# A change to a kernel

A Trainium2 kernel in raw Bass. Each change is traced through the code before it is run; then its result is given, and at the end why.

## The inputs

From the reference program:

~~~python
D_MODEL = 1024
BATCH = 1
SEQ = 256
DEPTH = 2
DEC_BATCH = 1
DEC_SEQ = 64
PAST_LEN = 256
CHUNK = 64
D_PLE = 256
N_ATT = (DEPTH + 1) // 2
N_REC = DEPTH // 2
HEAD_DIM = 64
FOX_HEADS = 8
Q_BLOCK = 128
SWA_HEADS = 8
SWA_KV_HEADS = 2
SWA_GROUP = SWA_HEADS // SWA_KV_HEADS
WINDOW = 128
WINDOW_CHUNKS = WINDOW // CHUNK
ML_HEADS = 4
ML_QK = 128
ML_V = 256
D_FF = 4096
CONV_W = 3
EPS = 1e-6
NEG = -1e30
ATT_SIZES = (FOX_HEADS * HEAD_DIM, FOX_HEADS * HEAD_DIM, FOX_HEADS * HEAD_DIM, FOX_HEADS, SWA_HEADS * HEAD_DIM, SWA_KV_HEADS * HEAD_DIM, SWA_KV_HEADS * HEAD_DIM)
REC_SIZES = (ML_HEADS * ML_QK, ML_HEADS * ML_QK, ML_HEADS * ML_V, ML_HEADS, ML_HEADS, ML_HEADS * ML_V)
ATT_IN = 3 * FOX_HEADS * HEAD_DIM + FOX_HEADS + SWA_HEADS * HEAD_DIM + 2 * SWA_KV_HEADS * HEAD_DIM
REC_IN = 2 * ML_HEADS * ML_QK + 2 * ML_HEADS * ML_V + 2 * ML_HEADS
ATT_OUT = (FOX_HEADS + SWA_HEADS) * HEAD_DIM
REC_OUT = ML_HEADS * ML_V
~~~

The reference program's inputs, by name, type and shape:

~~~text
x_prompt: float32 [1, 256, 1024]
x_sample: float32 [1, 64, 1024]
p_prompt: float32 [2, 1, 256, 256]
p_sample: float32 [2, 1, 64, 256]
cache_fox_k: float32 [1, 1, 256, 8, 64]
cache_fox_v: float32 [1, 1, 256, 8, 64]
cache_fox_logf: float32 [1, 1, 256, 8]
cache_swa_k: float32 [1, 1, 128, 2, 64]
cache_swa_v: float32 [1, 1, 128, 2, 64]
state_mlstm_c: float32 [1, 1, 4, 128, 256]
state_mlstm_n: float32 [1, 1, 4, 128]
state_mlstm_m: float32 [1, 1, 4]
state_ffn_conv: float32 [2, 1, 2, 4096]
ln_mix_pre: float32 [2, 1024]
ln_mix_post: float32 [2, 1024]
ln_ffn_pre: float32 [2, 1024]
ln_ffn_post: float32 [2, 1024]
w_att_in: float32 [1, 1024, 2312]
fox_fb: float32 [1, 8]
swa_sink: float32 [1, 8]
w_att_out: float32 [1, 1024, 1024]
w_rec_in: float32 [1, 1024, 3080]
rec_ig_b: float32 [1, 4]
rec_fg_b: float32 [1, 4]
rec_norm: float32 [1, 1024]
w_rec_out: float32 [1, 1024, 1024]
w_ffn_up: float32 [2, 1024, 8192]
ffn_conv_w: float32 [2, 3, 4096]
ffn_conv_b: float32 [2, 4096]
w_ffn_down: float32 [2, 4096, 1024]
w_ple: float32 [2, 256, 1024]
w_ple_gate: float32 [2, 1024, 1024]
~~~

## The kernel

This version passes the check below. Parts that the changes do not touch are left out, as marked.

~~~python
from contextlib import ExitStack
import concourse.bass as bass
from concourse import mybir
ACT = mybir.ActivationFunctionType
ALU = mybir.AluOpType
F32 = mybir.dt.float32
F32R = mybir.dt.float32r
X = mybir.AxisListType.X
P = 128
D = 1024
KT = D // P
TP, TS = 256, 64
T = TP + TS
FF = 4096
FT = FF // P
PAST = 256
HD = 64
NH = 8
MH, DK, DV = 4, 128, 256
EPS = 1e-6
NEG = -1e30
R = 4
TOK = [(0, 128), (128, 128), (256, 64)]
TURNED = [(slice(0, P), slice(0, P)), (slice(P, TP), slice(0, P)), (slice(T - P, T), slice(TS, P))]
ATT_COLS = [2056, 2184] + [1544 + P * p for p in range(4)] + [512 * j + P * p for p in range(4) for j in range(3)]
REC_UNITS = ([("q", h) for h in range(4)] + [("k", h) for h in range(4)] + [("v", j) for j in range(4)] + [("og", 0), ("og", 1), ("v", 4), ("v", 5)]
             + [("og", 2), ("og", 3), ("v", 6), ("v", 7)] + [("og", j) for j in range(4, 8)])
REC_COLS = [{"q": 0, "k": 512, "v": 1024, "og": 2056}[kind] + P * j for kind, j in REC_UNITS]
REC_AT = {unit: i for i, unit in enumerate(REC_UNITS)}
UNITS, at = {}, 0
for l, n_in in ((0, len(ATT_COLS)), (1, len(REC_COLS))):
    for name, n in ((f"in{l}", n_in), (f"out{l}", 8), (f"ple_a{l}", 1), (f"up{l}", 2 * FT), (f"down{l}", FT), (f"ple_b{l}", 1), (f"gate{l}", 8)):
        UNITS[name] = at
        at += n
N_UNITS = at
AHEAD = 3
FIRST = 2
WARM = 16
K_ORDER = [4, 5, 6, 7, 0, 1, 2, 3]
def attention_events():
    e = [("u", 4), ("cache", 4), ("pe", 0), ("pe", 1), ("par", 0), ("u", 5),
         ("S", 0), ("pe", 2), ("pe", 3), ("vt", 0), ("norm", 0), ("u", 6), ("PT", 0), ("cache", 0),
         ("S", 1), ("cache", 1), ("par", 2), ("par", 3), ("u", 7), ("norm", 1), ("PV", 0), ("narrow", 0), ("cache", 2), ("cache", 3), ("o", 0), ("u", 8),
         ("PT", 1), ("S", 2), ("u", 9), ("norm", 2), ("PV", 1), ("vt", 1), ("lf", 0), ("o", 1), ("u", 10)]
    for s in range(2, 6):
        e += [("PT", s), ("S", s + 1)]
        e += [("u", 2 * s + 7), ("norm", s + 1)] if s < 5 else [("norm", s + 1), ("u", 2 * s + 7)]
        e += [("PV", s)] + ([("vt", s - 1)] if s > 2 else [])
        e += [("o", s)] + ([("u", 2 * s + 8)] if s < 5 else [])
    e += [("PT", 6), ("S", 7)]
    e += [("out", k) for k in range(4)] + [("norm", 7), ("PV", 6), ("o", 6), ("out", 4), ("out", 5), ("PT", 7), ("out", 6), ("PV", 7), ("o", 7)]
    return e
def attention_steps_of_vector():
    e = [step for step in attention_events() if step[0] != "norm"]
    behind = {0: ("pe", 3), 1: ("par", 3)}
    for s in range(8):
        e.insert(e.index(behind.get(s, ("S", s))) + 1, ("norm", s))
    return e
def recurrent_events():
    def units(*at):
        return [("unit", i) for i in at]
    e = units(0, 1) + [("stats",)] + units(2) + [("narrow",)] + units(3, 4, 5, 6) + [("rows",)] + units(7)
    e += [("spread", h) for h in range(MH)] + units(8) + [("W", 0), ("ktok", 0)] + units(9) + [("W", 1), ("ktok", 1)] + units(10) + [("vtok", 0)] + units(11)
    e += [("Y", 0)] + units(12) + [("scale", 0), ("vtok", 1), ("W", 2), ("ktok", 2)] + units(13) + [("Y", 1), ("Cs", 0)] + units(14)
    e += [("scale", 1), ("heads", 0)] + units(15) + [("W", 3), ("ktok", 3)] + units(16) + [("vtok", 2), ("Cs", 1)] + units(17) + [("Y", 2)] + units(18)
    e += [("scale", 2), ("heads", 1)] + units(19) + [("Cs", 2)] + units(20) + [("vtok", 3)] + units(21) + [("Y", 3)] + units(22) + [("scale", 3), ("heads", 2)]
    e += units(23) + [("Cs", 3)]
    return e + [("out", 0), ("out", 1), ("heads", 3)] + [("out", k) for k in range(2, 6)]
def group_order():
    o = [("par", 1)] + [("x", j) for j in range(KT)] + [("in0", i) for i in range(4)]
    for name, i in attention_events():
        if name == "u":
            o.append(("in0", i))
        elif name == "PT":
            o += [("pt_e", i), ("pt_o", i), ("pt_s", i)]
        elif name == "PV":
            o.append(("o", i))
        elif name == "narrow":
            o.append(("narrow0", 0))
        elif name in ("par", "cache", "vt", "pe", "lf"):
            o.append((name, i))
        elif (name, i) == ("out", 0):
            o += [("out0", 0), ("out0", 1)]
    for l in range(2):
        if l:
            for e in recurrent_events():
                if e[0] == "unit":
                    o.append(("in1", e[1]))
                elif e[0] == "narrow":
                    o.append(("narrow1", 0))
                elif e[0] in ("rows", "spread", "W", "ktok", "Cs"):
                    o.append((e[0], e[1] if len(e) > 1 else 0))
                elif e[0] in ("vtok", "heads"):
                    o += [(e[0], 2 * e[1]), (e[0], 2 * e[1] + 1)]
                elif e[0] == "Y":
                    o += [("Y", 3 * e[1] + t) for t in range(3)]
                elif e == ("out", 0):
                    o += [("out1", 0), ("out1", 1)]
        o += [(f"out{l}", i) for i in range(2, 8)]
        ple = [(f"ple{l}", i) for i in range(8)]
        o += [("Cp", h) for h in range(MH)] + ple[0:4] if l else [("kt", 0), ("kt", 1)] + ple[0:2] + [("kt", i) for i in range(2, 5)] + ple[2:4]
        o += [(f"up{l}", i) for i in range(2 * FT)]
        o += [(f"down{l}", 0), (f"cs{l}", 0)] + [(f"down{l}", i) for i in range(1, 8)] + ple[4:8]
        o += [(f"gate{l}", i) for i in range(8 if l == 0 else 7)]
    return o + [("y", 0), ("y", 1), ("y", 2), ("gate1", 7), ("y", 3), ("y", 4), ("y", 5), ("y_end", 0), ("y_end", 1)]
GROUPS = {key: n for n, key in enumerate(group_order())}
assert len(GROUPS) == len(group_order())
def group_banks():
    fixed = {("pt_e", 7): 4, ("pt_o", 7): 5, ("pt_s", 7): 6}
    fixed.update({("o", s): 7 for s in range(8)})
    fixed.update({("y_end", 0): 4, ("y_end", 1): 5})
    fixed.update({("x", j): b for j, b in enumerate((4, 5, 6, 7, 2, 3, 4, 6))})
    fixed.update({("par", 1): 3, ("in0", 4): 6, ("in0", 5): 7})
    fixed.update({(f"ple{l}", i): 4 + i for l in range(2) for i in (2, 3)})
    upper = ("rows", "spread", "W", "Y", "Cs")
    banks, turn, last, previous = [], [0, 0], {}, []
    for n, key in enumerate(group_order()):
        b = fixed.get(key)
        if b is None:
            k = int(key[0] in upper)
            b = 4 * k + turn[k] % 4
            turn[k] += 1
        banks.append(b)
        previous.append(last.get(b))
        last[b] = n
    return banks, previous
BANKS, PREVIOUS = group_banks()
NORMS = {f"{stage}{l}": 4 * l + i for l in range(2) for i, stage in enumerate(("mixpre", "mixpost", "ffnpre", "ffnpost"))}
DIRECT = 3
WHOLE = ("mixpre0", "mixpre1")
ADDED = {stage: range(DIRECT + 1 if stage.startswith("ffnpre") else 1, KT if stage in WHOLE else KT - 1) for stage in NORMS}
def added(stage, n):
    return sum(len(ADDED[s]) for s in NORMS if NORMS[s] < NORMS[stage]) + n
def eights(stage, j):
    return 8 * (NORMS[stage] // 2) + j + 1
def encoder_step(nc, I, O):
    ctx = ExitStack()
    with ctx:
        def sb(name, shape, dt=F32):
            return ctx.enter_context(nc.sbuf_tensor(name, shape, dt))
        made = {}
        def sem(name):
            if name not in made:
                made[name] = ctx.enter_context(nc.semaphore(name))
            return made[name]
        ARENA = 2 * FT * T * 4
# ... lines 147 to 149 left out
        FH = nc_at("hidden_hi", [P, FT, T], F32R, offset=base)
        FL = nc_at("hidden_lo", [P, FT, T], F32R, offset=base + FT * T * 4)
        scr0 = base + 8 * T * 4
        scr1 = base + FT * T * 4 + 24 * T * 4
        OH, OL = FH[:, 0:8, :], FL[:, 24:32, :]
        cursor = [scr0]
        def scratch(name, shape, dt=F32):
            n = 4
            for s in shape[1:]:
                n *= s
            a = cursor[0]
            cursor[0] += (n + 31) // 32 * 32
            assert cursor[0] <= scr1, (name, cursor[0] - scr1)
            return nc_at(name, shape, dt, offset=a)
# ... lines 164 to 196 left out
        QB = scratch("QB", [P, 8, P])
        MFox = scratch("MFox", [P, 384])
        MSwa = scratch("MSwa", [P, 256])
        MS = scratch("MS", [P, T])
# ... lines 201 to 214 left out
        MT = scratch("MT", [P, 448])
        C = scratch("C", [P, MH, DV + 1])
        Y = scratch("Y", [P, 2, 3, DV])
        wide = scratch("wide", [P, KT, 100], F32R)
        NM = scratch("NM", [P, T], F32R)
        selM = scratch("selM", [P, MH], F32R)
        G = scratch("G", [P, T])
# ... lines 222 to 226 left out
        xT = sb("xT", [P, KT, T])
# ... lines 228 to 244 left out
        PC = sb("PC", [P, 2, P])
        NC = sb("NC", [P, 2, P])
# ... lines 247 to 254 left out
        ident = sb("ident", [P, P])
        ones = sb("ones", [P, P])
# ... lines 257 to 262 left out
        bank = [ctx.enter_context(nc.psum_tensor(f"bank{i}", [P, 512], F32)) for i in range(8)]
# ... lines 264 to 266 left out
        def gid(name, i=0):
            return GROUPS[name, i]
        def gbank(g):
            return bank[BANKS[g]]
        def done(g):
            return bank_done[BANKS[g]]
        READ = {}
        def read_by(name, signal, n, earlier=0):
            for i in range(n):
                READ[gid(name, i)] = (signal, earlier + i + 1)
# ... lines 277 to 315 left out
        def bank_free(eng, g):
            if PREVIOUS[g] is not None:
                name, value = READ[PREVIOUS[g]]
                eng.wait_ge(sem(name), value)
        def bank_full(eng, g, it=0):
            signal, value = FULL[g]
            eng.wait_ge(signal, value + it)
        def y_columns(half):
            return slice(0, 512) if half == 0 else slice(512, 896)
        def x_added(eng, stage, j):
            eng.wait_ge(sem("x_vector"), KT * (NORMS[stage] // 2) + j + 1)
        def add_squares(eng, ops, stage):
            base = ADDED[stage][0] - 1
            for n, j in enumerate(ADDED[stage]):
                eng.wait_ge(sem("sq"), 8 * NORMS[stage] + j + 1)
                if n:
                    eng.wait_ge(sem("sq_added"), added(stage, n))
                ops.tensor_tensor(sqb[:, base, :], sqb[:, base, :], sqb[:, j, :], ALU.add).then_inc(sem("sq_added"), 1)
        def pieces(s):
            n = T if s > 3 else P + TS
            return [(4, 0, 0, P), (4, P, P, TP), (5, 0, 384, P), (5, P, 384 + P, TP), (6, 0, 768, n)]
        block = ctx.enter_context(nc.Block())
        @block.sync
        def _(sp):
# ... lines 340 to 342 left out
            def col_unit(w, c):
                return w[:, c:c + P].rearrange("(k p) c -> p k c", p=P)
            def load(u, src):
                if u >= R:
                    sp.wait_ge(lo_ready, u - R + 1)
                dst = raw[:, u % R, :].rearrange("p (k c) -> p k c", k=src.shape[1])
                sp.dma_start(dst, src).then_inc(raw_landed[u % R], 16)
# ... lines 350 to 363 left out
            def bias_loads():
                sp.dma_start(kcache[:], I["cache_fox_k"][0, 0].rearrange("(t p) h d -> p t (h d)", p=P)).then_inc(ld_cache, 16)
                sp.dma_start(bcol[:, 0:1], I["fox_fb"].rearrange("a h -> h a"), allow_slow_non_contiguous=True).then_inc(sem("ld_bias"), 16)
                sp.dma_start(bcol[0:4, 1:2], I["rec_ig_b"].rearrange("a h -> h a"), allow_slow_non_contiguous=True).then_inc(sem("ld_bias"), 16)
                sp.dma_start(bcol[0:4, 2:3], I["rec_fg_b"].rearrange("a h -> h a"), allow_slow_non_contiguous=True).then_inc(sem("ld_bias"), 16)
                sp.dma_start(bcol[0:4, 3:4], I["state_mlstm_m"][0].rearrange("a h -> h a"), allow_slow_non_contiguous=True).then_inc(sem("ld_bias"), 16)
            def value_loads():
                sp.dma_start(vcache[:], I["cache_fox_v"][0, 0].rearrange("(t p) h d -> p t (h d)", p=P)).then_inc(ld_cache, 16)
                sp.dma_start(clf[:], I["cache_fox_logf"][0, 0].rearrange("(t p) h -> p t h", p=P)).then_inc(ld_cache, 16)
            def parameter_loads():
                sp.dma_start(prow[0:96, 1, :], I["ffn_conv_w"][1].rearrange("t (j c) -> (t j) c", c=P)).then_inc(par, 16)
                sp.dma_start(prow[96:128, 1, :], I["ffn_conv_b"][1].rearrange("(j c) -> j c", c=P)).then_inc(par, 16)
                sp.dma_start(nrow[0:64, 1, :], I["state_ffn_conv"][1, 0].rearrange("r (j c) -> (r j) c", c=P)).then_inc(par, 16)
                for i, nm in enumerate(("ln_mix_pre", "ln_mix_post", "ln_ffn_pre", "ln_ffn_post")):
                    sp.dma_start(nrow[64 + 8 * i:72 + 8 * i, 1, :], I[nm][1].rearrange("(j c) -> j c", c=P)).then_inc(par, 16)
                sp.dma_start(nrow[96:104, 1, :], I["rec_norm"][0].rearrange("(j c) -> j c", c=P)).then_inc(par, 16)
            beside = {R: first_loads, 6: bias_loads, 7: value_loads, 8: parameter_loads}
            for l in range(2):
# ... lines 382 to 420 left out
        def _(pool):
# ... lines 422 to 424 left out
            def link(ins):
                n[0] += 1
                ins.then_inc(ch, 1)
                pool.wait_ge(ch, n[0])
# ... lines 429 to 434 left out
            link(g.memset(cst[:, 1:2], 1.0))
            g.memset(ones[:], 1.0).then_inc(sem("const"), 1)
            link(g.memset(MFox[:], 0.0))
            link(g.affine_select(out=MFox[:, 256:384], in_=MFox[:, 256:384], compare_op=ALU.is_ge, fill=NEG, base=0,
# ... lines 439 to 451 left out
            pool.wait_ge(sem("const2"), 1)
            pool.wait_ge(sem("x_even"), KT // 2)
            pool.wait_ge(sem("x_odd"), KT // 2)
            g.memset(PTs[0:TS, P:3 * P], 0.0).then_inc(sem("PT_zero"), 1)
            st = sem("stored")
            n_st = [0]
            def store(dst, src, short_rows=False):
                pool.dma_start(dst, src, allow_slow_non_contiguous=short_rows).then_inc(st, 16)
                n_st[0] += 1
            for l in range(2):
                if l == 0:
                    def spread_queries(s):
                        pool.wait_ge(sem("in_read0"), 3 + s if s < 4 else 7 + 3 * (s - 4))
                        tile = 4 + s if s < 4 else s - 4
                        g.tensor_copy(QB[0:64, s, 0:64], mix[0:64, tile, TP:T]).then_inc(sem("queries"), 1)
                        g.tensor_copy(QB[64:128, s, 64:128], mix[64:128, tile, TP:T]).then_inc(sem("queries"), 1)
# ... lines 468 to 487 left out
                else:
# ... lines 489 to 493 left out
                    pool.dma_start(C[:, :, DV:DV + 1], I["state_mlstm_n"][0, 0].rearrange("h (k a) -> k h a", a=1),
                                   allow_slow_non_contiguous=True).then_inc(sem("ld_state"), 16)
                    pool.dma_start(m0[:], I["state_mlstm_m"][0].to_broadcast([P, MH])).then_inc(sem("ld_state"), 16)
                    g.memset(NM[:].bitcast(F32), 0.0)
# ... lines 498 to 542 left out
                def ffn_round(it):
                    for s in range(2):
                        pool.wait_ge(sem(f"gelu{l}"), it * 2 + (s + 1))
                        pool.wait_ge(sem(f"us{l}"), it * 2 + (s + 1))
                        g.tensor_tensor(fb[:, s, 0:TP], cv[:, s, 0:TP], us[:, s, 0:TP], ALU.mult)
                        g.tensor_tensor(fb[:, s, TP:T], cv[:, s, TP + 2:T + 2], us[:, s, TP:T], ALU.mult)
                        tail = gp[:, s, 192:324].rearrange("p (b r) -> p b r", b=2)[:, :, 64:66]
                        dst = cs[:, :, bass.ds(it * 2 + s, 1)].rearrange("p (b r) j -> p b (r j)", b=2)
                        g.tensor_copy(dst, tail).then_inc(sem(f"f{l}"), 1)
# ... lines 552 to 562 left out
        def _(pe):
            mmul = nc.tensor.matmul
            trans = nc.tensor.transpose
            def block3(u, k, out, rh, rl, first, last, end):
                a, b = wh[:, u % R, k * P:(k + 1) * P], wl[:, u % R, k * P:(k + 1) * P]
                mmul(out, a, rh[:, k, :], start=first, stop=False)
                mmul(out, a, rl[:, k, :], start=False, stop=False)
                m = mmul(out, b, rh[:, k, :], start=False, stop=last)
                if end:
                    m.then_inc(unit_used, 1)
            def unit(u, out, rh, rl, first=True, last=True, hook=None, it=0, ks=range(8)):
                if 0 in ks:
                    pe.wait_ge(lo_ready, it + (u + 1))
                for k in ks:
                    if hook:
                        hook(k)
                    block3(u, k, out, rh, rl, first and k == 0, last and k == 7, k == 7)
# ... lines 580 to 596 left out
            def prenorm_waits(stage):
                return [lambda k: pe.wait_ge(sem("h_hi"), eights(stage, k)), lambda k: pe.wait_ge(sem("h_lo"), eights(stage, k))]
            def tile_sums(j, first, last=False):
                for t, c in enumerate((0, P, T - P)):
                    m = mmul(bank[4][:, t:t + 1], sqb[:, j, c:c + P], ones[:, 0:1], start=first and t == 0, stop=last, skip_group_check=True)
                if last:
                    m.then_inc(sem("sq_sum"), 1)
            def stats(stage):
                base = ADDED[stage][0] - 1
                pe.wait_ge(sem("sq_added"), added(stage, len(ADDED[stage])))
                tile_sums(base, base == 0, stage in WHOLE)
                if stage not in WHOLE:
                    pe.wait_ge(sem("sq"), 8 * NORMS[stage] + KT)
                    tile_sums(KT - 1, False, True)
            def spread_rms(stage):
                pe.wait_ge(sem("rcol"), NORMS[stage] + 1)
                for t, (t0, n) in enumerate(TOK):
                    m = mmul(bank[5][:, t0:t0 + n], rcol[:, t:t + 1].to_broadcast([P, P]), ident[:, P - n:P], start=True, stop=True)
                m.then_inc(sem("rms_rows"), 1)
            def rms_at(stage, at):
                return lambda k: spread_rms(stage) if k == at else None
            def turn_rows(gi, n_rows, src, col):
                for t in range(3):
                    m = trans(gbank(gi)[:, t * P:(t + 1) * P], src(t)[:, col * P:(col + 1) * P], ident[:])
                m.then_inc(done(gi), 1)
# ... lines 622 to 624 left out
            def parameters(i):
                l, rows = i // 2, (prow, nrow)[i % 2]
                n = (P, 96 + 8 * l)[i % 2]
                gi = gid("par", i)
                bank_free(pe, gi)
                trans(gbank(gi)[:, 0:n], rows[0:n, l, :], ident[0:n, 0:n]).then_inc(done(gi), 1)
            for i in range(WARM):
                mmul(bank[7][:, 0:P], ones[:], ident[:], start=True, stop=True)
# ... lines 633 to 635 left out
            def turn_x(j):
                gi = gid("x", j)
                bank_free(pe, gi)
                turn_rows(gi, T, lambda t: xtok[:, t, :], j)
            def first_units():
                out = [gbank(gid("in0", i))[:, 0:T] for i in range(FIRST)]
                def hi_hi(i, k):
                    if k == 0:
                        bank_free(pe, gid("in0", i))
                        pe.wait_ge(hi_ready, i + 1)
                    pe.wait_ge(sem("h_hi"), k + 1)
                    mmul(out[i], wh[:, i, k * P:(k + 1) * P], hH[:, k, :], start=k == 0, stop=False)
                def lo_hi(i, k):
                    if k == 0:
                        pe.wait_ge(lo_ready, i + 1)
                    mmul(out[i], wl[:, i, k * P:(k + 1) * P], hH[:, k, :], start=False, stop=False)
                def hi_lo(i, k):
                    pe.wait_ge(sem("h_lo"), k + 1)
                    m = mmul(out[i], wh[:, i, k * P:(k + 1) * P], hL[:, k, :], start=False, stop=k == 7)
                    if k == 7:
                        m.then_inc(unit_used, 1)
                for j in range(6):
                    turn_x(j)
                for i in range(2):
                    mmul(out[1][:, 0:P], ones[:], ident[:], start=True, stop=True)
                turn_x(6)
                turn_x(7)
                for k in range(3):
                    hi_hi(0, k)
                for k in range(3):
                    lo_hi(0, k)
                hi_hi(0, 3)
                lo_hi(0, 3)
                hi_lo(0, 0)
                hi_lo(0, 1)
                for k in range(4):
                    hi_hi(1, k)
                hi_lo(1, 0)
                hi_lo(1, 1)
                for k in (2, 3):
                    for i in range(FIRST):
                        hi_lo(i, k)
                for k in (4, 5):
                    hi_hi(0, k)
                    lo_hi(0, k)
                    hi_hi(1, k)
                for k in range(6):
                    lo_hi(1, k)
                for k in (6, 7):
                    for i in range(FIRST):
                        hi_hi(i, k)
                        lo_hi(i, k)
                for k in range(4, 8):
                    for i in range(FIRST):
                        hi_lo(i, k)
            def narrow(l):
                gi = gid(f"narrow{l}", 0)
                bank_free(pe, gi)
# ... lines 694 to 703 left out
            def in_unit(l, i, hook=None, ks=range(8)):
                gi = gid(f"in{l}", i)
                if 0 in ks:
                    bank_free(pe, gi)
                unit(UNITS[f"in{l}"] + i, gbank(gi)[:, 0:T], hH, hL, hook=hook, ks=ks)
            def out_block(l, i, at):
                gi, u = gid(f"out{l}", i), UNITS[f"out{l}"] + i
                pe.wait_ge(sem(f"o_lo{l}"), at + 1)
                if at == 0:
                    bank_free(pe, gi)
                    pe.wait_ge(lo_ready, u + 1)
                block3(u, K_ORDER[at] if l == 0 else at, gbank(gi)[:, 0:T], OH, OL, at == 0, at == 7, at == 7)
            def out_blocks(l, at):
                for i in range(2):
                    out_block(l, i, at)
            def input_attention():
                first_units()
                in_unit(0, 2)
                def norm_steps(k):
                    if k == 3:
                        stats("mixpre0")
                    elif k == 6:
                        spread_rms("mixpre0")
                in_unit(0, 3, norm_steps)
                for name, i in attention_events():
                    if name == "u":
                        in_unit(0, i)
                    elif name == "par":
                        if i == 0:
                            pe.wait_ge(sem("ld_par0"), 16 * 2)
                        if i == 2:
                            pe.wait_ge(sem("ld_par1"), 16 * 8)
                        parameters(i)
                    elif name == "pe":
                        if i == 0:
                            pe.wait_ge(sem("ld_pe"), 64)
                        gi = gid("pe", i)
                        bank_free(pe, gi)
                        turn_rows(gi, T, lambda t: petok[:, i // 2, t, :], i % 2)
                    elif name == "cache":
                        turn_cache(i)
                    elif name == "narrow":
                        narrow(0)
                    elif name == "lf":
                        turn_forget()
                    elif name == "vt":
                        turn_tok(name, i)
                    elif name == "S":
                        scores(i)
                    elif name == "PT":
                        turn_weights(i)
                    elif name == "PV":
                        values(i)
                    elif name == "out":
                        out_blocks(0, i)
                for at in range(7):
                    out_block(0, 2, at)
                out_blocks(0, 7)
                out_block(0, 2, 7)
            def turn_cache(j):
                gi = gid("cache", j)
                bank_free(pe, gi)
                if j == 4:
                    pe.wait_ge(sem("ld_band"), 16 * 3)
                else:
                    pe.wait_ge(sem("ld_cache"), 16 * 3)
                for t in range(2 if j < 4 else 1):
                    m = trans(gbank(gi)[:, t * P:(t + 1) * P], kcache[:, t, j * P:(j + 1) * P] if j < 4 else kcs[:], ident[:])
                m.then_inc(done(gi), 1)
            def turn_forget():
                gi = gid("lf")
                bank_free(pe, gi)
                pe.wait_ge(sem("lf_ready"), 1)
                for t, (t0, n) in enumerate(TOK):
                    trans(gbank(gi)[0:n, t * 8:t * 8 + 8], lfz[0][:, t0:t0 + n], ident[0:8, 0:8])
                for t in range(2):
                    m = trans(gbank(gi)[0:8, 64 + t * P:64 + (t + 1) * P], clf[:, t, :], ident[:])
                m.then_inc(done(gi), 1)
            def turn_tok(name, i):
                gi = gid(name, i)
                bank_free(pe, gi)
                src = (sqb[:, 4, :] if i == 0 else sqb[:, i - 1, :]) if name == "vt" else (kplain[:] if i == 0 else kT[:, i - 1, :])
                pe.wait_ge(sem("in_read0"), (2 if i == 0 else 9 + 3 * (i - 1)) if name == "vt" else (1 if i == 0 else 8 + 3 * (i - 1)))
                for t, (tokens, _) in enumerate(TURNED):
                    m = trans(gbank(gi)[:, t * P:(t + 1) * P], src[:, tokens], ident[:])
                m.then_inc(done(gi), 1)
            def scores(s):
# ... lines 791 to 825 left out
                mmul(bank[6][:, 0:w], QB[:, s, :], kc, start=not fox, stop=True, skip_group_check=True)
                mmul(bank[6][:, w:w + TS], QB[:, s, :], k[:, TP:T], start=False, stop=True, skip_group_check=True).then_inc(sem("s_done"), 1)
            def turn_weights(s):
                b = s % 2
# ... lines 830 to 840 left out
                for i in range(n):
                    trans(gbank(gi)[:, i * P:(i + 1) * P], S_sb[:, b, 768 + i * P:768 + (i + 1) * P], ident[:])
                trans(gbank(gi)[:, n * P:(n + 1) * P], S_sb[:, b, 768 + n * P - 64:768 + n * P + 64], ident[:]).then_inc(done(gi), 1)
            def values(s):
                fox, p = s > 3, s % 4
# ... lines 846 to 851 left out
                V = Vtok if fox else Stok
# ... lines 853 to 870 left out
            def prompt_state(h):
                gi = gid("Cp", h)
                bank_free(pe, gi)
                pe.wait_ge(sem("Kg"), MH)
                pe.wait_ge(sem("vtok_read"), 8)
                for t in range(2):
                    m = mmul(gbank(gi)[:, 0:DV + 1], Kg[:, h, t, :], Vaug[:, h, t, :], start=t == 0, stop=t == 1)
                m.then_inc(done(gi), 1)
            def input_recurrent():
                for e in recurrent_events():
# ... lines 881 to 899 left out
                    elif name == "spread":
# ... lines 901 to 904 left out
                        pe.wait_ge(sem("sel_M"), 1)
                        mmul(gbank(gi)[:, 0:T], selM[:, h:h + 1].to_broadcast([P, P]), NM[:], start=True, stop=True).then_inc(done(gi), 1)
                    elif name == "W":
                        h = a[0]
# ... lines 909 to 913 left out
                        mmul(b[:, TP:TP + P], k[:, P:TP], q[:, P:TP], start=True, stop=True)
                        mmul(b[:, 384:448], k[:, T - P:T], q[:, TP:T], start=True, stop=True).then_inc(done(gi), 1)
                    elif name == "ktok":
                        h = a[0]
# ... lines 918 to 938 left out
                        pe.wait_ge(sem("P"), h + 1)
# ... lines 940 to 951 left out
                    elif name == "Cs":
# ... lines 953 to 955 left out
                        pe.wait_ge(sem("Kg"), h + 1)
                        mmul(gbank(gi)[:, 0:DV + 1], Kg[:, h, 2, :], Vaug[:, h, 2, :], start=True, stop=True).then_inc(done(gi), 1)
                    elif name == "heads":
                        h = a[0]
# ... lines 960 to 966 left out
            for l in range(2):
# ... lines 968 to 1023 left out
                for i in range(8):
# ... lines 1025 to 1029 left out
                    if i == 0:
                        gi = gid(f"cs{l}", 0)
                        bank_free(pe, gi)
                        trans(gbank(gi)[:, 0:P], cs[:].rearrange("p a j -> p (a j)"), ident[:]).then_inc(done(gi), 1)
                stats(f"ffnpost{l}")
                ple_blocks(4, 5)
# ... lines 1036 to 1040 left out
                def turn_y(half):
                    tiles = range(4 * half, 4 + 3 * half)
                    for t, (t0, n) in enumerate(TOK):
                        gi = gid("y", 3 * half + t)
                        bank_free(pe, gi)
                        pe.wait_ge(sem("x_out1"), tiles[-1] + 1)
                        for i, j in enumerate(tiles):
                            m = trans(gbank(gi)[0:n, i * P:(i + 1) * P], xT[:, j, t0:t0 + n], ident[:])
                        m.then_inc(done(gi), 1)
                def turn_last_tile():
                    pe.wait_ge(sem("x_out1"), 8)
                    for gi, tokens in ((gid("y_end", 0), TOK[:2]), (gid("y_end", 1), TOK[2:])):
                        bank_free(pe, gi)
                        for t, (t0, n) in enumerate(tokens):
                            m = trans(gbank(gi)[0:n, t * P:(t + 1) * P], xT[:, 7, t0:t0 + n], ident[:])
                        m.then_inc(done(gi), 1)
# ... lines 1057 to 1066 left out
        def _(act):
            A = nc.scalar.activation
            for i, nm in enumerate(("ln_mix_pre", "ln_mix_post", "ln_ffn_pre", "ln_ffn_post")):
                act.dma_start(nrow[64 + 8 * i:72 + 8 * i, 0, :], I[nm][0].rearrange("(j c) -> j c", c=P)).then_inc(sem("ld_norms0"), 16)
            act.dma_start(nrow[0:64, 0, :], I["state_ffn_conv"][0, 0].rearrange("r (j c) -> (r j) c", c=P)).then_inc(sem("ld_norms0"), 16)
            def hi(u, it=None):
                if it is None:
                    if u >= N_UNITS:
                        return
                    act.wait_ge(raw_landed[u % R], 16 * (u // R + 1))
                    if u >= R:
                        act.wait_ge(unit_used, u - R + 1)
                else:
                    act.wait_ge(raw_landed[u % R], it * 16 + 16 * (u // R + 1))
                    act.wait_ge(unit_used, it * 4 + (u - R + 1))
                A(wh[:, u % R, :], raw[:, u % R, :], ACT.Copy).then_inc(hi_ready, 1)
            def root(stage):
                act.wait_ge(sem("sq_sum"), NORMS[stage] + 1)
                A(ms[:], bank[4][:, 0:3], ACT.Sqrt, scale=1.0 / D, bias=cst[:, 5:6]).then_inc(sem("root"), 1)
            def table(function):
                A(mark[:], mark[:], function)
            def prenorm(l, j, col):
                A(hH[:, j, :], xT[:, j, :], ACT.Copy, scale=NC[:, l, col + j:col + j + 1]).then_inc(sem("h_hi"), 1)
                A(sqb[:, j, :], xT[:, j, :], ACT.Square).then_inc(sem("sq"), 1)
            def tok_copy(name, i):
                gi = gid(name, i)
                b = gbank(gi)
                bank_full(act, gi)
                dst, c = (Stok, P if name == "vt" else 0) if i == 0 else ((Vtok if name == "vt" else Ktok), (i - 1) * P)
                t = 1 if (name, i) == ("kt", 0) else 0
                A(dst[:, t:3, c:c + P], b[:, t * P:3 * P].rearrange("p (t c) -> p t c", c=P), ACT.Copy).then_inc(sem(f"{name}_read"), 1)
            def weights(s):
                b = s % 2
                for i, (_, _, c, w) in enumerate(pieces(s)):
                    act.wait_ge(sem("s_moved"), 5 * s + i + 1)
                    A(S_sb[:, b, c:c + w], S_sb[:, b, c:c + w], ACT.Exp, scale=-1.0, bias=nmax[:, b, i:i + 1],
                      accum_out=aden[:, b, i:i + 1]).then_inc(sem("s_exp"), 1)
                if s < 4:
                    act.wait_ge(sem("sink_in"), s + 1)
                    A(es[:, b, :], dm[:, b, :], ACT.Exp).then_inc(sem("sink_exp"), 1)
            def pt_copy(s):
                gi = gid("pt_e", s)
                bank_full(act, gi)
                if s:
                    act.wait_ge(done(gid("o", s - 1)), s)
                A(PTe[:], gbank(gi)[:, 0:384], ACT.Copy).then_inc(sem("pt_e"), 1)
                gi = gid("pt_s", s)
                bank_full(act, gi)
                n = 2 if s > 3 else 1
                A(PTs[:, 0:n * P], gbank(gi)[:, 0:n * P], ACT.Copy)
                A(PTs[TS:P, n * P:(n + 1) * P], gbank(gi)[TS:P, n * P:(n + 1) * P], ACT.Copy).then_inc(sem("pt_s"), 1)
            def o_hi(s):
                gi = gid("o", s)
                bank_full(act, gi)
                A(OH[:, K_ORDER[s], :], gbank(gi)[:, 0:T], ACT.Copy).then_inc(sem("o_hi0"), 1)
            def input_attention():
                act.wait_ge(sem("const"), 1)
                table(ACT.Sqrt)
                hi(0)
                act.wait_ge(sem("par_in"), 1)
                for j in range(KT):
                    gi = gid("x", j)
                    if j % 2:
                        bank_full(act, gi)
                        x_tile = gbank(gi)[:, 0:T]
                    else:
                        act.wait_ge(sem("x_even"), j // 2 + 1)
                        x_tile = xT[:, j, :]
                    A(hH[:, j, :], x_tile, ACT.Copy, scale=NC[:, 0, 64 + j:65 + j]).then_inc(sem("h_hi"), 1)
                    if j == 3:
                        hi(1)
                hi(2)
                hi(3)
                for j in range(1, KT, 2):
                    act.wait_ge(sem("h_lo"), j + 1)
                    A(xT[:, j, :], gbank(gid("x", j))[:, 0:T], ACT.Copy).then_inc(sem("x_odd"), 1)
                for j in range(KT):
                    if j % 2:
                        act.wait_ge(sem("x_odd"), j // 2 + 1)
                    A(sqb[:, j, :], xT[:, j, :], ACT.Square).then_inc(sem("sq"), 1)
                hi(4)
                root("mixpre0")
                table(ACT.Exp)
# ... lines 1150 to 1190 left out
            def input_recurrent():
# ... lines 1192 to 1196 left out
                A(selM[0:4, :], ident[0:4, 0:4], ACT.Copy)
                A(selM[32:36, :], ident[0:4, 0:4], ACT.Copy).then_inc(sem("sel_M"), 1)
                for e in recurrent_events():
                    name, a = e[0], e[1:]
# ... lines 1201 to 1269 left out
            for l in range(2):
# ... lines 1271 to 1284 left out
                def prompt_state(h):
                    gi = gid("Cp", h)
                    bank_full(act, gi)
                    A(Cp[:, h, :], gbank(gi)[:, 0:DV + 1], ACT.Copy).then_inc(sem("Cp"), 1)
                def ple_copy(i):
                    gi = gid(f"ple{l}", i)
                    bank_full(act, gi)
                    A(ple_a[:, i, :] if i < 2 else sqb[:, i, :], gbank(gi)[:, 0:T], ACT.Copy).then_inc(sem("ple_sb"), 1)
# ... lines 1293 to 1339 left out
                for i in range(8):
                    for q in range(4):
                        if q == 3:
                            gi = gid(f"down{l}", i)
                            bank_full(act, gi)
                            A(sqb[:, i, :], gbank(gi)[:, 0:T], ACT.Square).then_inc(sem("sq"), 1)
                            A(mix[:, i, :], gbank(gi)[:, 0:T], ACT.Copy, scale=NC[:, l, 88 + i:89 + i]).then_inc(sem("ffn_mixed"), 1)
                            if i == 7:
                                root(f"ffnpost{l}")
                        hi(u0 + 4 * i + q + R)
                    if i == 6:
                        table(ACT.Sqrt)
                def x_hi(i):
                    x_added(act, f"ffnpost{l}", i)
                    A(OH[:, i, :], xT[:, i, :], ACT.Copy).then_inc(sem("xs_hi"), 1)
                for i in range(4, 7):
                    ple_copy(i)
                x_hi(0)
                ple_copy(7)
                hi(UNITS[f"ple_b{l}"] + R)
                for i in range(1, 8):
                    x_hi(i)
                table(ACT.Sigmoid)
                for i in range(8):
                    gi = gid(f"gate{l}", i)
                    bank_full(act, gi)
                    if i >= 2:
                        act.wait_ge(sem(f"x_out{l}"), i - 1)
                    A(sgb[:, i % 2, :], gbank(gi)[:, 0:T], ACT.Sigmoid).then_inc(sem("sigm"), 1)
                    hi(UNITS[f"gate{l}"] + i + R)
                    if l == 0 and i:
                        act.wait_ge(sem("x_out0"), i)
                        prenorm(1, i - 1, 64)
                    if l == 1 and i >= 6:
                        c = y_columns(i - 6)
                        for t, (_, n) in enumerate(TOK):
                            gi = gid("y", 3 * (i - 6) + t)
                            bank_full(act, gi)
# ... lines 1378 to 1391 left out
        def _(dve):
            V = nc.vector
            def lo(u, it=None):
                if it is None:
                    if u >= N_UNITS:
                        return
                    dve.wait_ge(hi_ready, u + 1)
                else:
                    dve.wait_ge(hi_ready, it * 4 + (u + 1))
                V.tensor_tensor(wl[:, u % R, :], raw[:, u % R, :], wh[:, u % R, :].bitcast(F32), ALU.subtract).then_inc(lo_ready, 1)
            def prenorm_lo(stage, l, j, col):
                dve.wait_ge(sem("h_hi"), eights(stage, j))
                V.scalar_tensor_tensor(out=hL[:, j, :], in0=xT[:, j, :], scalar=NC[:, l, col + j:col + j + 1],
                                       in1=hH[:, j, :].bitcast(F32), op0=ALU.mult, op1=ALU.subtract).then_inc(sem("h_lo"), 1)
            def inverse_root(stage):
                dve.wait_ge(sem("root"), NORMS[stage] + 1)
                V.reciprocal(rcol[:], ms[:]).then_inc(sem("rcol"), 1)
            def rms_rows(stage):
                dve.wait_ge(sem("rms_rows"), NORMS[stage] + 1)
                V.tensor_copy(rstd[:], bank[5][:, 0:T]).then_inc(sem("rstd"), 1)
                dve.wait_ge(sem("rstd"), NORMS[stage] // 2 + 1)
            def postnorm(stage, low, lag, between):
# ... lines 1414 to 1417 left out
                for j in range(KT):
                    V.tensor_tensor(mix[:, j, :], mix[:, j, :], bank[5][:, 0:T], ALU.mult).then_inc(sem("post_vector"), 1)
                    dve.wait_ge(sem("post_vector"), k0 + j + 1)
                    V.tensor_tensor(xT[:, j, :], xT[:, j, :], mix[:, j, :], ALU.add).then_inc(sem("x_vector"), 1)
                    if j + 1 in between and j + 1 < KT:
                        lo(between[j + 1])
# ... lines 1424 to 1427 left out
                lo(between[KT])
            def scaled(l, i, dst, rows=slice(0, P), factor=None, src_rows=None, last=True, name=None):
                sr = src_rows or rows
                src = gbank(gid(name or f"in{l}", i))[sr, 0:T]
                if factor is None:
                    ins = V.tensor_tensor(dst, src, rstd[sr, :], ALU.mult)
                else:
                    ins = V.scalar_tensor_tensor(out=dst, in0=src, scalar=factor, in1=rstd[sr, :], op0=ALU.mult, op1=ALU.mult)
                if last:
                    ins.then_inc(sem(f"in_read{l}"), 1)
                return ins
# ... lines 1439 to 1481 left out
            def normalise(s):
                b = s % 2
                dve.wait_ge(sem("s_exp"), 5 * s + 5)
                if s < 4:
                    dve.wait_ge(sem("sink_exp"), s + 1)
                    V.tensor_tensor(aden[:, b, :], aden[:, b, :], es[:, b, :], ALU.add).then_inc(sem("a_inv"), 1)
                    dve.wait_ge(sem("a_inv"), 2 * s + 1)
                V.reciprocal(ainv[:, b, :], aden[:, b, :]).then_inc(sem("a_inv"), 1)
                dve.wait_ge(sem("a_inv"), 2 * s + 2 if s < 4 else s + 5)
                for i, (_, _, c, w) in enumerate(pieces(s)):
                    V.tensor_scalar(S_sb[:, b, c:c + w], S_sb[:, b, c:c + w], ainv[:, b, i:i + 1], None, ALU.mult).then_inc(sem("p_ready"), 1)
            def pt_copy(s):
                gi = gid("pt_o", s)
                bank_full(dve, gi)
                if s:
                    dve.wait_ge(done(gid("o", s - 1)), s)
                V.tensor_copy(PTo[:], gbank(gi)[:, 0:384]).then_inc(sem("pt_o"), 1)
            def o_lo(s):
                dve.wait_ge(sem("o_hi0"), s + 1)
                j = K_ORDER[s]
                V.tensor_tensor(OL[:, j, :], gbank(gid("o", s))[:, 0:T], OH[:, j, :].bitcast(F32), ALU.subtract).then_inc(sem("o_lo0"), 1)
            V.memset(xtok[TS:P, 2, :], 0.0).then_inc(sem("pads"), 1)
            V.memset(petok[TS:P, :, 2, :], 0.0).then_inc(sem("pads"), 1)
            def input_attention():
                def par_in(i):
                    bank_full(dve, gid("par", i))
                    n = (P, 96 + 8 * (i // 2))[i % 2]
                    V.tensor_copy((PC, NC)[i % 2][:, i // 2, 0:n], gbank(gid("par", i))[:, 0:n]).then_inc(sem("par_in"), 1)
                def sink_rows(half):
                    src = sinkb[:].rearrange("p (a b) -> p a b", b=2)[:, :, half:half + 1]
                    rows = slice(64 * half, 64 * half + 64)
                    V.tensor_copy(sink5[:, :, 2 * half:2 * half + 1], src)
                    V.tensor_copy(sink5[:, :, 2 * half + 1:2 * half + 2], src)
                    V.tensor_copy(sink5[rows, :, 4:5], src[rows]).then_inc(sem("sinks"), 1)
                    if half:
                        dve.wait_ge(sem("sinks"), 2)
                        V.tensor_scalar(nsink5[:].rearrange("p a b -> p (a b)"), sink5[:].rearrange("p a b -> p (a b)"), -1.0, None, ALU.mult).then_inc(sem("sinks"), 1)
                def x_in(j):
                    gi = gid("x", j)
                    bank_full(dve, gi)
                    V.tensor_copy(xT[:, j, :], gbank(gi)[:, 0:T]).then_inc(sem("x_even"), 1)
                def h_low(j):
                    dve.wait_ge(sem("h_hi"), j + 1)
                    x_tile = gbank(gid("x", j))[:, 0:T] if j % 2 else xT[:, j, :]
                    V.scalar_tensor_tensor(out=hL[:, j, :], in0=x_tile, scalar=NC[:, 0, 64 + j:65 + j], in1=hH[:, j, :].bitcast(F32),
                                           op0=ALU.mult, op1=ALU.subtract).then_inc(sem("h_lo"), 1)
                par_in(1)
                x_in(0)
                x_in(2)
                lo(0)
                h_low(0)
                h_low(1)
                x_in(4)
                x_in(6)
                h_low(2)
                h_low(3)
                lo(1)
                for j in range(4, 8):
                    h_low(j)
                lo(2)
                lo(3)
                add_squares(dve, V, "mixpre0")
                lo(4)
                inverse_root("mixpre0")
                dve.wait_ge(sem("ld_band"), 16 * 3)
                sink_rows(0)
                sink_rows(1)
# ... lines 1549 to 1606 left out
            def cache_in(j):
                gi = gid("cache", j)
                bank_full(dve, gi)
                if j < 4:
                    V.tensor_copy(kcT[:, j, :], gbank(gi)[:, 0:PAST]).then_inc(sem("cache_read"), 1)
                    return
                for half in range(2):
                    for grp in range(2):
                        ins = V.tensor_copy(kcdup[64 * half:64 * half + 64, grp, :], gbank(gi)[64 * grp:64 * grp + 64, 0:P])
                ins.then_inc(sem("cache_read"), 1)
# ... lines 1617 to 1623 left out
                def total(c, n, terms, first):
                    return V.tensor_tensor_scan(out=Frow[:, c:c + n], data0=one.to_broadcast([8, n]), data1=terms, initial=first,
                                                op0=ALU.mult, op1=ALU.subtract)
# ... lines 1627 to 1668 left out
                def link(ins):
                    ns[0] += 1
                    ins.then_inc(st, 1)
                    dve.wait_ge(st, ns[0])
                u0 = UNITS["in1"]
                def in1_read(i):
                    bank_full(dve, gid("in1", i))
                    kind, j = REC_UNITS[i]
                    if kind == "k":
                        scaled(1, i, mix[:, 4 + j, :], factor=DK ** -0.5)
                    else:
                        scaled(1, i, {"q": mix, "v": sqb, "og": sig}[kind][:, j, :])
# ... lines 1681 to 1698 left out
                def head_scale(h):
                    b = h % 2
                    r, f = yf["r"][:, b, :], yf["f"][:, b, :]
                    dve.wait_ge(sem("Yroot"), h + 1)
                    link(V.tensor_tensor(f, yf["w"][:, b, :], r, ALU.mult))
                    for t in range(3):
                        rows = TURNED[t][1]
                        V.tensor_scalar(Y[rows, b, t, :], gbank(gid("Y", 3 * h + t))[rows, 0:DV], f[rows, t:t + 1], None, ALU.mult).then_inc(sem("Yn"), 1)
# ... lines 1707 to 1749 left out
                        V.tensor_tensor(Pm[TS:P, h % 2, 384:448], gbank(gi)[TS:P, 384:448], Dm[TS:P, h, 384:448], ALU.mult).then_inc(sem("P"), 1)
# ... lines 1751 to 1773 left out
            for l in range(2):
# ... lines 1775 to 1824 left out
                def x_lo(j):
                    dve.wait_ge(sem("xs_hi"), 8 * l + j + 1)
                    V.tensor_tensor(OL[:, j, :], xT[:, j, :], OH[:, j, :].bitcast(F32), ALU.subtract).then_inc(sem("xs_lo"), 1)
                u = UNITS[f"gate{l}"]
                postnorm(f"ffnpost{l}", x_lo, 1, {1: u + 2, 8: u + 3})
                for i in range(8):
# ... lines 1831 to 1838 left out
                    dve.wait_ge(sem("sg"), 8 * l + i + 1)
                    V.tensor_tensor(xT[:, i, :], xT[:, i, :], sgb[:, i % 2, :], ALU.add).then_inc(sem(f"x_out{l}"), 1)
                    if l == 0 and i:
                        prenorm_lo("mixpre1", 1, i - 1, 64)
# ... lines 1843 to 1848 left out
_OUTS = [
# ... lines 1850 to 1857 left out
def kernel(**inputs):
# ... lines 1859 to 1863 left out
    for name, a in inputs.items():
        a = np.ascontiguousarray(a)
        arrays[f"in_{name}"] = a
        ins[name] = nc.dram_tensor(f"in_{name}", a.shape, F32, kind="ExternalInput").ap()
    outs = {n: nc.dram_tensor(f"out_{n}", s, F32, kind="ExternalOutput").ap() for n, s in _OUTS}
# ... lines 1869 to 1872 left out
~~~

## The check

Each version is built for the chip and then run in the instruction-level simulator with its race detector on. The run must end, and the outputs must be finite and agree with the reference within bounds. A version can fail by a data race, a semaphore race, a deadlock, NaN or inf, wrong values, a read of memory that it has not written, or a refusal by the build. The simulator fills memory that was never written with NaN and refuses most reads of bytes that still belong to an earlier tile.

## Change 1, to the kernel above

~~~diff
--- before.py
+++ after.py
@@ -35,12 +35,12 @@
 N_UNITS = at
 AHEAD = 3
 FIRST = 2
-WARM = 16
+WARM = 12
 K_ORDER = [4, 5, 6, 7, 0, 1, 2, 3]
 def attention_events():
     e = [("u", 4), ("cache", 4), ("pe", 0), ("pe", 1), ("par", 0), ("u", 5),
-         ("S", 0), ("pe", 2), ("pe", 3), ("vt", 0), ("norm", 0), ("u", 6), ("PT", 0), ("cache", 0),
-         ("S", 1), ("cache", 1), ("par", 2), ("par", 3), ("u", 7), ("norm", 1), ("PV", 0), ("narrow", 0), ("cache", 2), ("cache", 3), ("o", 0), ("u", 8),
+         ("S", 0), ("pe", 2), ("pe", 3), ("vt", 0), ("norm", 0), ("u", 6), ("PT", 0),
+         ("S", 1), ("cache", 0), ("cache", 1), ("par", 2), ("par", 3), ("u", 7), ("norm", 1), ("PV", 0), ("narrow", 0), ("cache", 2), ("cache", 3), ("o", 0), ("u", 8),
          ("PT", 1), ("S", 2), ("u", 9), ("norm", 2), ("PV", 1), ("vt", 1), ("lf", 0), ("o", 1), ("u", 10)]
     for s in range(2, 6):
         e += [("PT", s), ("S", s + 1)]
@@ -105,11 +105,13 @@
     return o + [("y", 0), ("y", 1), ("y", 2), ("gate1", 7), ("y", 3), ("y", 4), ("y", 5), ("y_end", 0), ("y_end", 1)]
 GROUPS = {key: n for n, key in enumerate(group_order())}
 assert len(GROUPS) == len(group_order())
+OUT_BANK = 7
 def group_banks():
     fixed = {("pt_e", 7): 4, ("pt_o", 7): 5, ("pt_s", 7): 6}
     fixed.update({("o", s): 7 for s in range(8)})
     fixed.update({("y_end", 0): 4, ("y_end", 1): 5})
     fixed.update({("x", j): b for j, b in enumerate((4, 5, 6, 7, 2, 3, 4, 6))})
+    fixed[("out1", 2)] = OUT_BANK
     fixed.update({("par", 1): 3, ("in0", 4): 6, ("in0", 5): 7})
     fixed.update({(f"ple{l}", i): 4 + i for l in range(2) for i in (2, 3)})
     upper = ("rows", "spread", "W", "Y", "Cs")
@@ -656,18 +658,16 @@
                         m.then_inc(unit_used, 1)
                 for j in range(6):
                     turn_x(j)
-                for i in range(2):
-                    mmul(out[1][:, 0:P], ones[:], ident[:], start=True, stop=True)
                 turn_x(6)
+                for k in range(2):
+                    hi_hi(0, k)
+                for k in range(2):
+                    hi_lo(0, k)
                 turn_x(7)
-                for k in range(3):
+                for k in (2, 3):
                     hi_hi(0, k)
-                for k in range(3):
+                for k in range(4):
                     lo_hi(0, k)
-                hi_hi(0, 3)
-                lo_hi(0, 3)
-                hi_lo(0, 0)
-                hi_lo(0, 1)
                 for k in range(4):
                     hi_hi(1, k)
                 hi_lo(1, 0)
@@ -720,9 +720,9 @@
                 first_units()
                 in_unit(0, 2)
                 def norm_steps(k):
-                    if k == 3:
+                    if k == 4:
                         stats("mixpre0")
-                    elif k == 6:
+                    elif k == 7:
                         spread_rms("mixpre0")
                 in_unit(0, 3, norm_steps)
                 for name, i in attention_events():
@@ -1122,11 +1122,12 @@
             def input_attention():
                 act.wait_ge(sem("const"), 1)
                 table(ACT.Sqrt)
-                hi(0)
                 act.wait_ge(sem("par_in"), 1)
                 for j in range(KT):
                     gi = gid("x", j)
-                    if j % 2:
+                    if j == 2:
+                        hi(0)
+                    if j % 2 or j == 0:
                         bank_full(act, gi)
                         x_tile = gbank(gi)[:, 0:T]
                     else:
@@ -1356,9 +1357,10 @@
                     ple_copy(i)
                 x_hi(0)
                 ple_copy(7)
-                hi(UNITS[f"ple_b{l}"] + R)
                 for i in range(1, 8):
                     x_hi(i)
+                    if i == 2:
+                        hi(UNITS[f"ple_b{l}"] + R)
                 table(ACT.Sigmoid)
                 for i in range(8):
                     gi = gid(f"gate{l}", i)
@@ -1519,18 +1521,22 @@
                 def x_in(j):
                     gi = gid("x", j)
                     bank_full(dve, gi)
+                    if j == 0:
+                        dve.wait_ge(sem("h_hi"), 1)
                     V.tensor_copy(xT[:, j, :], gbank(gi)[:, 0:T]).then_inc(sem("x_even"), 1)
                 def h_low(j):
                     dve.wait_ge(sem("h_hi"), j + 1)
+                    if j == 0:
+                        dve.wait_ge(sem("x_even"), 1)
                     x_tile = gbank(gid("x", j))[:, 0:T] if j % 2 else xT[:, j, :]
                     V.scalar_tensor_tensor(out=hL[:, j, :], in0=x_tile, scalar=NC[:, 0, 64 + j:65 + j], in1=hH[:, j, :].bitcast(F32),
                                            op0=ALU.mult, op1=ALU.subtract).then_inc(sem("h_lo"), 1)
                 par_in(1)
                 x_in(0)
+                h_low(0)
                 x_in(2)
+                h_low(1)
                 lo(0)
-                h_low(0)
-                h_low(1)
                 x_in(4)
                 x_in(6)
                 h_low(2)
~~~

### Trace

**Step 1. Hunks in order.**
- a. `WARM` 16→12: fewer warm-up matmuls into `bank[7]`.
- b. `("cache",0)` moves behind `("S",1)`; `S` is no group.
- c. `("out1",2)` fixed to bank 7; it leaves the rotation `turn[0]`.
- d. `first_units`: two dummy matmuls into `out[1]` removed; `hi_hi(0,0..1)`, `hi_lo(0,0..1)` move ahead of `turn_x(7)`; waits on `hi_ready`, `h_hi`, `h_lo`, `lo_ready`.
- e. `stats` at k=4, `spread_rms` at k=7 (banks 4, 5).
- f. ScalarE: `hi(0)` moves to j=2; j=0 reads the bank of `("x",0)`, bank 4.
- g. ScalarE: `hi(ple_b+R)` moves behind `x_hi(2)`.
- h. VectorE: `x_in(0)` waits `h_hi>=1`; `h_low(0)` waits `x_even>=1`; new order.

**Step 2. Banks at the start.** x0..x7 → 4,5,6,7,2,3,4,6; `par1` → 3; `in0` 0..3 → 0,1,2,3. PREVIOUS: x5←par1, x6←x0, x7←x2. The `READ` table and `FULL` are left out (lines 277 to 315).

**Step 3. Bank 4 (f, h).** New reader: ScalarE `A(hH[:,0,:], gbank(x0))` after `bank_full(act, gi)`, incrementing `h_hi` to 1. Can it collide with `x_in(0)`'s read of bank 4? The Trainium skill, "PSUM — Partial Sum Buffer", states that two engines reading one bank and quadrant together collide. `dve.wait_ge(sem("h_hi"), 1)` holds the VectorE copy until the ScalarE instruction completes. Can `turn_x(6)` overwrite bank 4 early? It waits for x0's release; any release by `x_in(0)` or later follows `h_hi>=1`, so the ScalarE read is covered through that chain. `h_low(0)` reads `xT[:,0]`, formerly covered through ScalarE's `x_even` wait; the new `x_even>=1` wait covers it directly. The later Square of `xT[:,0]` on ScalarE follows the wait `x_even>=2` at j=2. `NC` is behind `par_in>=1` on ScalarE, and VectorE sees it through `h_hi`.

**Step 4. Deadlock at the start (d, f, h).** By hand:
- ScalarE j0 needs x0: `h_hi=1`. VectorE `x_in(0)`: `x_even=1`; `h_low(0)`: `h_lo=1`; `x_in(2)` needs x2: `x_even=2`.
- ScalarE j1 needs x1: `h_hi=2`; VectorE `h_low(1)` reads bank 5 after it: `h_lo=2`.
- ScalarE `hi(0)` needs only `raw_landed[0]>=16`: `hi_ready=1`; VectorE `lo(0)`: `lo_ready=1`.
- PE turns x0..x6; x6 needs only x0's release. `hi_hi(0,0..1)` needs `hi_ready>=1`, `h_hi>=2`; `hi_lo(0,0..1)` needs `h_lo>=2`. None of these depend on x7.
- `turn_x(7)` needs x2's release; VectorE `x_in(4)`, `x_in(6)` need x4, x6, both turned. ScalarE j2..j3 then `hi(1)`; `h_low(2..3)`, `lo(1)`; j7 needs x7, turned by then.
No cycle appears.

**Step 5. Accumulation (d).** Unit 0: `hi_hi` k=0..7, `lo_hi` 0..3 then 4..7, `hi_lo` 0,1, then 2..7: 24 matmuls. Unit 1 is unchanged. The first write to `out[0]` is `hi_hi(0,0)` with `start=True`, likewise `hi_hi(1,0)` for `out[1]`, so the dummies were not needed for the bits and carried no waits or increments. `turn_x(7)` writes bank 6 while the group in bank 0 is open; a start clears only its own bank.

**Step 6. `WARM` and norm steps (a, e).** Bank 7's next writer x3 is on the same engine. `unit` calls `hook(k)` for k=0..7, so k=4 and k=7 both fire. `stats` waits `sq_added`, which needs VectorE past `lo(3)` and ScalarE's squares; neither needs unit 3 finished. `lo(4)` precedes `inverse_root` and needs `hi(4)`, which needs `unit_used>=1`, already given. Banks 4 and 5 are written later than before, still ahead of `("u",4)` in bank 6.

**Step 7. Cache move (b).** Group order is unchanged because `S` adds no group: `pt_s 0`, `cache 0`, `cache 1`. PE runs `scores(1)` before `turn_cache(0)`. Both orders of events derive from the same list; on VectorE `norm 1` stays behind `("par",3)`. `kcT[:,0]` serves the fox steps s>3, far later. `scores` and `scores_moved` are partly left out. `cache 0` is a rotating group in banks 0 to 3, apart from the score banks 4 to 6.

**Step 8. Bank 7 for `("out1",2)` (c).** Upper rotation count in layer 1: rows 1, spread 4 (turns 1–4), W0 5, W1 6, Y0–2 7–9, W2 10, Y3–5 11–13, Cs0 14, W3 15, Cs1 16, Y6–8 17–19, Cs2 20, Y9–11 21–23, Cs3 24. Y11 has turn 23 → bank 7. So PREVIOUS of `("out1",2)` is `("Y",11)`, and `bank_free` waits on its `READ` entry, which existed already for every Y group by `read_by`'s form. Its last printed reader is `head_scale(3)`, incrementing `Yn`; `("scale",3)` precedes `out`, so the wait is reachable. Y8 (turn 19, bank 7) precedes Y11, which shows that Y entries are in use as releases. No later group uses bank 7, so nothing overwrites it.

**Step 9. The shifted rotation.** Removing one group from `turn[0]` shifts every later lower group by one bank: `out1 3..7`, `Cp`, `ple1`, `up1`, `down1`, `cs1`, `gate1`, `y`. Does `up1` keep its loop form? It has 64 groups, a multiple of 4; a shift rotates the banks uniformly, and the first four get PREVIOUS among `out1 7`, `Cp`, `ple1 0..1`. Before: lower sequence out1 2..7, Cp0..3, ple0, ple1; the last four before `up1` are Cp2, Cp3, ple0, ple1 either way. Every group's predecessor four back is unchanged except `out1 3..6`. With heads6, heads7 following out1 0, out1 1 in order: old out1 2←out1 0? The sequence is out0, out1, heads6, heads7, out2: four back from out2 is `out1 0`. New: out3←`out1 0`, out4←`out1 1`, out5←heads6, out6←heads7, out7←out3, Cp0←out4. All are earlier groups read in index order, so each wait is reachable, and `out1 2` no longer waits on `out1 0`.

**Step 10. Completion counts per bank.** `done(g)` is `bank_done[BANKS[g]]`; `pt_copy` waits `done(gid("o",s-1))>=s`, so counts on bank 7 in layer 0 matter. `("out1",2)` comes later and signals through `unit_used` in `block3`, leaving those counts alone. How `FULL` counts is left out.

**Step 11. `hi(ple_b+R)` (g).** `ple_b+4` is `gate+3`. The order of `hi` calls is unchanged, so `hi_ready` counts hold. VectorE `postnorm` calls `lo(u+2)` after j=0 and `lo(u+3)` after all eight tiles. `x_hi(1..2)` need `x_vector` tiles 1, 2, which do not need `hi(gate+3)`. `hi(gate+3)` needs `unit_used` for `ple_b`, given by the ple blocks before the gates; formerly it stood even earlier. `x_hi(3..7)` follow freely.

**Step 12. Weighing.** No fault follows from the printed lines. The riskiest new access is ScalarE's read of bank 4 beside `x_in(0)`, closed by `dve.wait_ge(sem("h_hi"), 1)`. Residual risk lies in bank 7's release from `("Y",11)` and in the unseen `READ`, `FULL` and `scores` lines. The forecast is a pass.

Verdict before the run: it passes the check (chance of passing: 80 in 100).

### Result

The version passed the check. It also gave the right result on a Trainium2 chip.

## Why change 1 passed

A near version failed with a data race:

~~~text
PsumBankConflict: PSUM bank conflict (core 0): Activation READ(bank4) and the earlier DVE READ(bank4) both use PSUM bank 4, partitions 0-31, and nothing orders them: the earlier instruction is DVE instruction #4 and engine Activation is only synchronized with DVE instructions through #3.
Prior Instruction I-7459 : DVE TensorCopy wait:S[bank_done4]>=1 out=[dt.float32@xT_set:[[2560, 128], [1, 320]]] in=[dt.float32@bank4_set:[[512, 128], [1, 320]]]  update:S[x_even]++1
[cut]
~~~

From that version to this one:

~~~diff
--- before.py
+++ after.py
@@ -659,5 +659,4 @@
                 for j in range(6):
                     turn_x(j)
-                pe.wait_ge(sem("h_lo"), 1)
                 turn_x(6)
                 for k in range(2):
@@ -1523,8 +1522,12 @@
                     gi = gid("x", j)
                     bank_full(dve, gi)
+                    if j == 0:
+                        dve.wait_ge(sem("h_hi"), 1)
                     V.tensor_copy(xT[:, j, :], gbank(gi)[:, 0:T]).then_inc(sem("x_even"), 1)
                 def h_low(j):
                     dve.wait_ge(sem("h_hi"), j + 1)
-                    x_tile = gbank(gid("x", j))[:, 0:T] if j % 2 or j == 0 else xT[:, j, :]
+                    if j == 0:
+                        dve.wait_ge(sem("x_even"), 1)
+                    x_tile = gbank(gid("x", j))[:, 0:T] if j % 2 else xT[:, j, :]
                     V.scalar_tensor_tensor(out=hL[:, j, :], in0=x_tile, scalar=NC[:, 0, 64 + j:65 + j], in1=hH[:, j, :].bitcast(F32),
                                            op0=ALU.mult, op1=ALU.subtract).then_inc(sem("h_lo"), 1)
~~~

The change makes ScalarE a second reader of bank 4. With `if j % 2 or j == 0`, `A(hH[:, j, :], x_tile, ...)` takes tile 0 from PSUM, which `x_in(0)` on VectorE also copies. The Trainium skill, "PSUM — Partial Sum Buffer", states the rule: two engines on one bank and quadrant at once collide, even when both only read. `bank_full` orders each reader behind the transposes, not behind the other reader.

`dve.wait_ge(sem("h_hi"), 1)` in `x_in` holds the copy until the ScalarE instruction completes, since the increment rides on that instruction. `dve.wait_ge(sem("x_even"), 1)` then orders `h_low(0)` behind the write of `xT[:, 0, :]`.

The near version lacked the `h_hi` wait. Its message names I-7459, a DVE TensorCopy from `bank4` to `xT` that waits only on `bank_done4>=1` and increments `x_even`: that is `x_in(0)`. The Activation read is the `j == 0` copy into `hH`: it is ScalarE's only read of bank 4 before the wait on `x_even` at `j == 2`, which orders every later ScalarE instruction behind `x_in(0)`. The original kernel had the same bare `x_in(0)`, but there ScalarE waited on `x_even` and read `xT`, not the bank.

This version was also right on a chip. No run of the near version on a chip is shown; the same page gives status 1004 and mostly wrong reads when two such reads overlap.

The trace in hindsight. Step 3 decided it, naming the bank 4 readers and the `h_hi` wait.

Step 8 is false in "No later group uses bank 7": `4 + i` for `i in (2, 3)` fixes `("ple1", 3)` to bank 7, and it follows `("out1", 2)`, which becomes its PREVIOUS. The guard for that reuse lies in left-out lines (`READ`, `ple_blocks`). Step 9 lists `out1 7` among the predecessors of the first four `up1` groups, but these are `Cp` 2 and 3 and `ple1` 0 and 1 only, as its next sentence says.

Steps 3, 7, 8 and 10 rested on left-out `READ`, `FULL`, `scores` and `scores_moved`; the `READ` entry for `("Y", 11)` was a guess. The pass settles those doubts, including bank 4's release before `turn_x(6)` and bank 7's release from `("Y", 11)`.

To carry over. When a change lets a second engine read a PSUM bank that another engine already evacuates, check for a semaphore between the two reads, since a shared wait on the writer does not order them. When a group is pinned to a bank, list the fixed groups that follow it there as well as those before it.
